# A change to a kernel

A Trainium2 kernel in Tile. Each change is traced through the code before it is run; then its result is given, and at the end why.

## The inputs

From the reference program:

~~~python
D_MODEL = 1024
BATCH = 1
SEQ = 512
DEPTH = 2
CHUNK = 64
N_MIXERS = 2
N_ATTN_LAYERS = (DEPTH + 1) // 2
N_REC_LAYERS = DEPTH // 2
N_HEADS = 16
HEAD_DIM = D_MODEL // N_HEADS
LEFT_CHUNKS = 8
BAND_CHUNKS = LEFT_CHUNKS + 1
BAND = BAND_CHUNKS * CHUNK
MAX_REL_DIST = 128
N_REL = 2 * MAX_REL_DIST + 1
NEG_INF = -1e30
D_RNN = D_MODEL
N_RG_BLOCKS = 8
RG_BLOCK = D_RNN // N_RG_BLOCKS
CONV_WIDTH = 4
RG_C = 8.0
D_FF = 4 * D_MODEL
RMS_EPS = 1e-6
kernel_name = "hybrid_chunk_attn_rglru_trunk"
_drawn_inputs = setup_inputs
def setup_inputs(seed: int = 0) -> dict:
    key = jax.random.key(seed)
    ks = jax.random.split(key, 20)
    nrm = lambda k, shape, s: jax.random.normal(k, shape, jnp.float32) * s
    x = jax.random.normal(ks[0], (BATCH, SEQ, D_MODEL), jnp.float32)
    norm_mix = 1.0 + nrm(ks[1], (DEPTH, D_MODEL), 0.05)
    norm_mlp = 1.0 + nrm(ks[2], (DEPTH, D_MODEL), 0.05)
    attn_w_qkv = nrm(ks[3], (N_ATTN_LAYERS, D_MODEL, 3 * D_MODEL), D_MODEL ** -0.5)
    attn_w_o = nrm(ks[4], (N_ATTN_LAYERS, D_MODEL, D_MODEL), D_MODEL ** -0.5)
    attn_rel_bias = nrm(ks[5], (N_ATTN_LAYERS, N_HEADS, N_REL), 0.2)
    rec_w_in = nrm(ks[6], (N_REC_LAYERS, D_MODEL, 2 * D_RNN), D_MODEL ** -0.5)
    rec_b_in = nrm(ks[7], (N_REC_LAYERS, 2 * D_RNN), 0.02)
    rec_conv_w = nrm(ks[8], (N_REC_LAYERS, CONV_WIDTH, D_RNN), CONV_WIDTH ** -0.5)
    rec_conv_b = nrm(ks[9], (N_REC_LAYERS, D_RNN), 0.02)
    rec_w_ga = nrm(ks[10], (N_REC_LAYERS, N_RG_BLOCKS, RG_BLOCK, RG_BLOCK), RG_BLOCK ** -0.5)
    rec_b_ga = nrm(ks[11], (N_REC_LAYERS, N_RG_BLOCKS, RG_BLOCK), 0.02)
    rec_w_gx = nrm(ks[12], (N_REC_LAYERS, N_RG_BLOCKS, RG_BLOCK, RG_BLOCK), RG_BLOCK ** -0.5)
    rec_b_gx = nrm(ks[13], (N_REC_LAYERS, N_RG_BLOCKS, RG_BLOCK), 0.02)
    a0 = jax.random.uniform(ks[14], (N_REC_LAYERS, D_RNN), jnp.float32, 0.81, 0.998)
    s0 = a0 ** (1.0 / RG_C)
    rec_a_param = jnp.log(s0) - jnp.log1p(-s0)
    rec_w_o = nrm(ks[15], (N_REC_LAYERS, D_RNN, D_MODEL), D_RNN ** -0.5)
    rec_b_o = nrm(ks[16], (N_REC_LAYERS, D_MODEL), 0.02)
    mlp_w1 = nrm(ks[17], (DEPTH, D_MODEL, D_FF), D_MODEL ** -0.5)
    mlp_w2 = nrm(ks[18], (DEPTH, D_FF, D_MODEL), D_FF ** -0.5)
    norm_final = 1.0 + nrm(ks[19], (D_MODEL,), 0.05)
    return {"x": x, "norm_mix": norm_mix, "norm_mlp": norm_mlp,
            "attn_w_qkv": attn_w_qkv, "attn_w_o": attn_w_o, "attn_rel_bias": attn_rel_bias,
            "rec_w_in": rec_w_in, "rec_b_in": rec_b_in, "rec_conv_w": rec_conv_w,
            "rec_conv_b": rec_conv_b, "rec_w_ga": rec_w_ga, "rec_b_ga": rec_b_ga,
            "rec_w_gx": rec_w_gx, "rec_b_gx": rec_b_gx, "rec_a_param": rec_a_param,
            "rec_w_o": rec_w_o, "rec_b_o": rec_b_o,
            "mlp_w1": mlp_w1, "mlp_w2": mlp_w2, "norm_final": norm_final}
def setup_inputs(seed=0):
    import zlib
    import numpy as np
    out = dict(_drawn_inputs(seed))
    spreads = {}
    factors = {'rec_b_ga': 34.979, 'rec_b_gx': 8.0, 'rec_b_o': 4.962}
    for name, (base, spread) in spreads.items():
        noise = np.random.default_rng([zlib.crc32(name.encode()), seed]).standard_normal(out[name].shape)
        drawn = base * np.exp(spread * noise) if base else spread * noise
        out[name] = __import__('jax').numpy.asarray(drawn.astype(out[name].dtype))
    for name, factor in factors.items():
        out[name] = (out[name] * factor).astype(out[name].dtype)
    return out
~~~

## The kernel

This version passes the check below.

~~~python
from contextlib import ExitStack
import numpy as np
import concourse.bass as bass
import concourse.tile as tile
from concourse import mybir
from concourse._compat import with_exitstack
from concourse.masks import make_identity
F32 = mybir.dt.float32
F32R = mybir.dt.float32r
AF = mybir.ActivationFunctionType
ALU = mybir.AluOpType
P = 128
T = 512
D = 1024
KT = D // P
NH = 16
HD = 64
DFF = 4096
U = 256
EPS = 1e-6
NEG = -1e30
C_MIX0, C_MLP0, C_MIX1, C_MLP1, C_FIN = 0, 8, 16, 24, 32
C_BIN, C_CW, C_CB, C_BGA, C_BGX, C_AP, C_BO = 40, 56, 88, 96, 104, 112, 120
def f(ap):
    return ap.bitcast(F32)
@with_exitstack
def trunk(ctx: ExitStack, tc: tile.TileContext, xT, cols, win, wqkv, wo, rwin, rga, rgx, rwo, w1, w2, out):
    nc = tc.nc
    V, S, G, PE = nc.vector, nc.scalar, nc.gpsimd, nc.tensor
    per = ctx.enter_context(tc.tile_pool(name="per", bufs=1))
    wraw = ctx.enter_context(tc.tile_pool(name="wraw", bufs=3))
    wsp = ctx.enter_context(tc.tile_pool(name="wsp", bufs=5))
    wk = ctx.enter_context(tc.tile_pool(name="wk", bufs=2))
    ps = ctx.enter_context(tc.tile_pool(name="ps", bufs=4, space=bass.MemoryType.PSUM))
    def mmp(name):
        return ps.tile([P, T], F32, name=name, tag="mm")
    def atp(name):
        return ps.tile([P, T], F32, name=name, tag="at")
    cst = per.tile([P, P], F32, name="cst")
    hT = [per.tile([P, T], F32, name=f"hT{k}") for k in range(KT)]
    hnH = [per.tile([P, T], F32R, name=f"hnH{k}") for k in range(KT)]
    hnL = [per.tile([P, T], F32R, name=f"hnL{k}") for k in range(KT)]
    ident = per.tile([P, P], F32, name="ident")
    ones = per.tile([P, P], F32, name="ones")
    epsb = per.tile([P, 1], F32, name="epsb")
    nc.scalar.dma_start(cst, cols)
    for k in range(KT):
        nc.sync.dma_start(hT[k], xT[k * P : (k + 1) * P, :])
    make_identity(nc, ident)
    G.memset(ones, 1.0)
    G.memset(epsb, EPS)
    plan = []
    state = {"next": 0, "ready": []}
    AHEAD = 4
    HK = 4
    def fetch():
        i = state["next"]
        state["next"] += 1
        src, r0, c0 = plan[i]
        raw = wraw.tile([P, HK, U], F32, name=f"wr{i}", tag="wr")
        H = wsp.tile([P, HK, U], F32R, name=f"wh{i}", tag="wh")
        L = wsp.tile([P, HK, U], F32R, name=f"wl{i}", tag="wl")
        nc.sync.dma_start(raw, src[r0 : r0 + HK * P, c0 : c0 + U].rearrange("(k p) c -> p k c", p=P))
        S.copy(H, raw)
        V.tensor_sub(L, raw, f(H))
        state["ready"].append((H, L))
    def want(n=2):
        while len(state["ready"]) < n + AHEAD and state["next"] < len(plan):
            fetch()
        got = [state["ready"].pop(0) for _ in range(n)]
        return (lambda k, c: got[k // HK][0][:, k % HK, c]), (lambda k, c: got[k // HK][1][:, k % HK, c])
    def add(src, r0, c0, nk):
        for h in range(0, nk, HK):
            plan.append((src, r0 + h * P, c0))
    for g in range(4):
        for part in range(3):
            add(wqkv, 0, part * D + g * U, KT)
        if g % 2 == 1:
            for u in range(4):
                add(wo, (g // 2) * 512, u * U, 4)
    def add_mlp(layer):
        a = [(w1[layer], 0, g * D + u * U, KT) for g in range(4) for u in range(4)]
        b = [(w2[layer], g * D, u * U, KT) for g in range(4) for u in range(4)]
        seq = a[:4]
        for i in range(12):
            seq += [a[4 + i], b[i]]
        for s_ in seq + b[12:]:
            add(*s_)
    add_mlp(0)
    for u in range(8):
        add(rwin, 0, u * U, KT)
    for u in range(4):
        add(rwo, 0, u * U, KT)
    add_mlp(1)
    def mm3(acc, WH, WL, XH, XL, start, stop):
        PE.matmul(acc, WH, XL, start=start, stop=False)
        PE.matmul(acc, WH, XH, start=False, stop=False)
        PE.matmul(acc, WL, XH, start=False, stop=stop)
    class Norm:
        def __init__(self, name, gain):
            self.name, self.gain, self.acc = name, gain, None
        def feed(self, k, split=True):
            if split:
                g = cst[:, self.gain + k : self.gain + k + 1]
                S.activation(hnH[k], hT[k], AF.Copy, scale=g)
                V.scalar_tensor_tensor(hnL[k], hT[k], g, f(hnH[k]), ALU.mult, ALU.subtract)
            if self.acc is None:
                self.acc = wk.tile([P, T], F32, name=f"{self.name}acc", tag="nacc")
                S.activation(self.acc, hT[k], AF.Square)
            else:
                sq = wk.tile([P, T], F32, name=f"{self.name}sq{k}", tag="nsq")
                S.activation(sq, hT[k], AF.Square)
                V.tensor_add(self.acc, self.acc, sq)
        def rstd(self):
            acc = mmp(f"{self.name}ss")
            PE.matmul(acc, ones, self.acc, start=True, stop=True)
            std = wk.tile([P, T], F32, name=f"{self.name}std", tag="nstd", bufs=1)
            S.activation(std, acc, AF.Sqrt, bias=epsb, scale=1.0 / D)
            r = wk.tile([P, T], F32, name=f"{self.name}r", tag="nr")
            V.reciprocal(r, std)
            return r
    n0 = Norm("n0", C_MIX0)
    for k in range(KT):
        n0.feed(k)
    r0 = n0.rstd()
    rt = wk.tile([P, 4], F32, name="rt", bufs=1)
    rps = mmp("rps")
    for t in range(4):
        PE.matmul(rps[:, 2 * t : 2 * t + 2], n0.acc[:, t * P : (t + 1) * P], ones[:, 0:2], start=True, stop=True)
    S.activation(rt, rps[:, 0:8:2], AF.Sqrt, bias=epsb, scale=1.0 / D)
    V.reciprocal(rt, rt)
    nm1 = Norm("nm1", C_MLP0)
    with ExitStack() as actx:
        ab = actx.enter_context(tc.tile_pool(name="ab", bufs=1))
        a2 = actx.enter_context(tc.tile_pool(name="a2", bufs=2))
        oHL = {}
        for g in range(4):
            bias = ab.tile([P, 4, T], F32, name=f"bias{g}", tag="bias")
            nc.scalar.dma_start(bias[:, :, 2 * P :], win[4 * g : 4 * g + 4].rearrange("h p j -> p h j"))
            for h in range(4):
                G.tensor_copy(bias[:, h, 0 : 2 * P], bias[:, h, 2 * P : 2 * P + 1].to_broadcast([P, 2 * P]))
            G.memset(bias[0:HD, :, T - HD :], NEG)
            q, kk = {}, {}
            WH, WL = want()
            for j in range(2):
                acc = mmp(f"q{g}{j}")
                c = slice(j * P, (j + 1) * P)
                for k in range(KT):
                    mm3(acc, WH(k, c), WL(k, c), hnH[k], hnL[k], k == 0, k == KT - 1)
                tmp = a2.tile([P, T], F32, name=f"tq{g}{j}", tag="tmp")
                V.scalar_tensor_tensor(tmp, acc, HD**-0.5, r0, ALU.mult, ALU.mult)
                for hh in range(2):
                    own = slice(hh * HD, (hh + 1) * HD)
                    oth = slice((1 - hh) * HD, (2 - hh) * HD)
                    qt_ = ab.tile([P, T], F32R, name=f"q{g}{j}{hh}", tag=f"q{hh}", bufs=2)
                    S.copy(qt_[own], tmp[own])
                    V.tensor_sub(qt_[oth], tmp[own], f(qt_[own]))
                    q[j, hh] = qt_
            WH, WL = want()
            for j in range(2):
                acc = mmp(f"k{g}{j}")
                c = slice(j * P, (j + 1) * P)
                for k in range(KT):
                    mm3(acc, WH(k, c), WL(k, c), hnH[k], hnL[k], k == 0, k == KT - 1)
                tmp = a2.tile([P, T], F32, name=f"tk{g}{j}", tag="tmp")
                V.tensor_mul(tmp, acc, r0)
                for hh in range(2):
                    own = slice(hh * HD, (hh + 1) * HD)
                    oth = slice((1 - hh) * HD, (2 - hh) * HD)
                    kh = ab.tile([P, T], F32R, name=f"kh{g}{j}{hh}", tag=f"kh{hh}", bufs=2)
                    kl = ab.tile([P, T], F32R, name=f"kl{g}{j}{hh}", tag=f"kl{hh}", bufs=2)
                    S.copy(kh[own], tmp[own])
                    V.tensor_copy(kh[oth], tmp[own])
                    V.tensor_sub(kl[own], tmp[own], f(kh[own]))
                    V.tensor_copy(kl[oth], f(kl[own]))
                    kk[j, hh] = (kh, kl)
            WH, WL = want()
            vt = ab.tile([P, 4, 2, 4, HD], F32R, name=f"v{g}", tag="v", bufs=2)
            for t in range(4):
                acc = mmp(f"v{g}{t}")
                ts_ = slice(t * P, (t + 1) * P)
                for k in range(KT):
                    mm3(acc[:, :U], hnH[k][:, ts_], hnL[k][:, ts_], WH(k, slice(0, U)), WL(k, slice(0, U)), k == 0, k == KT - 1)
                av = acc[:, :U].rearrange("p (j h d) -> p j h d", j=2, h=2)
                for hh in range(2):
                    S.activation(vt[:, t, :, 3 * hh, :], av[:, :, hh, :], AF.Copy, scale=rt[:, t : t + 1])
                    V.scalar_tensor_tensor(
                        vt[:, t, :, 1 + hh, :], av[:, :, hh, :], rt[:, t : t + 1],
                        f(vt[:, t, :, 3 * hh, :]), ALU.mult, ALU.subtract,
                    )
            seg = [0, P, 3 * P, 6 * P]
            for j in range(2):
                o = a2.tile([P, T], F32, name=f"o{g}{j}", tag="o", bufs=1)
                for hh in range(2):
                    nm = f"{g}{j}{hh}"
                    kh, kl = kk[j, hh]
                    s0, s1, s2 = atp(f"s0{nm}"), atp(f"s1{nm}"), atp(f"s2{nm}")
                    sc = [s0[:, 0:P], s0[:, P : 3 * P], s1[:, : 3 * P], s2]
                    pt = a2.tile([P, 10 * P], F32, name=f"p{nm}", tag="p")
                    mx = a2.tile([P, 4], F32, name=f"mx{nm}", tag="mx")
                    sm = a2.tile([P, 4], F32, name=f"sm{nm}", tag="sm")
                    for t in range(4):
                        n = (t + 1) * P
                        PE.matmul(sc[t], q[j, hh][:, t * P : n], kl[:, :n], start=True, stop=False)
                        PE.matmul(sc[t], q[j, hh][:, t * P : n], kh[:, :n], start=False, stop=True)
                        V.tensor_tensor_reduce(
                            out=pt[:, seg[t] : seg[t] + n], in0=sc[t], in1=bias[:, 2 * j + hh, T - n :],
                            scale=1.0, scalar=-3.0e38, op0=ALU.add, op1=ALU.max, accum_out=mx[:, t : t + 1],
                        )
                    V.tensor_scalar(mx, mx, -1.0, None, ALU.mult)
                    for t in range(4):
                        n = (t + 1) * P
                        S.activation(
                            pt[:, seg[t] : seg[t] + n], pt[:, seg[t] : seg[t] + n], AF.Exp,
                            bias=mx[:, t : t + 1], accum_out=sm[:, t : t + 1],
                        )
                    V.reciprocal(sm, sm)
                    for t in range(4):
                        n = (t + 1) * P
                        V.tensor_scalar(pt[:, seg[t] : seg[t] + n], pt[:, seg[t] : seg[t] + n], sm[:, t : t + 1], None, ALU.mult)
                    x0, x1, x2 = atp(f"x0{nm}"), atp(f"x1{nm}"), atp(f"x2{nm}")
                    dst = {}
                    for t in range(4):
                        dst[0, t] = (x0, t * P)
                        if t >= 1:
                            dst[1, t] = (x1, (t - 1) * P)
                        if t >= 2:
                            dst[2, t] = (x2, (t - 2) * P)
                    dst[3, 3] = (x1, 3 * P)
                    for kt in range(4):
                        for t in range(kt, 4):
                            b, c = dst[kt, t]
                            PE.transpose(b[:, c : c + P], pt[:, seg[t] + kt * P : seg[t] + (kt + 1) * P], ident)
                    pH = a2.tile([P, 10 * P], F32R, name=f"pH{nm}", tag="pH")
                    pL = a2.tile([P, 10 * P], F32R, name=f"pL{nm}", tag="pL")
                    for b, c, n in ((x0, 0, T), (x1, T, T), (x2, 2 * T, 2 * P)):
                        S.copy(pH[:, c : c + n], b[:, :n])
                        V.tensor_sub(pL[:, c : c + n], b[:, :n], f(pH[:, c : c + n]))
                    pseg = [(0, 512), (512, 384), (1024, 256), (896, 128)]
                    oa = mmp(f"oa{nm}")
                    for kt in range(4):
                        c, n = pseg[kt]
                        vv = vt[:, kt, j, 2 * hh : 2 * hh + 2, :].rearrange("p s d -> p (s d)")
                        PE.matmul(oa[:, T - n :], vv, pL[:, c : c + n], start=kt == 0, stop=False)
                        PE.matmul(oa[:, T - n :], vv, pH[:, c : c + n], start=False, stop=kt == 3)
                    own = slice(hh * HD, (hh + 1) * HD)
                    oth = slice((1 - hh) * HD, (2 - hh) * HD)
                    ax = a2.tile([P, T], F32, name=f"ax{nm}", tag="ax", bufs=1)
                    S.copy(ax[own], oa[oth])
                    V.tensor_add(o[own], oa[own], ax[own])
                oH = ab.tile([P, T], F32R, name=f"oH{g}{j}", tag="oH", bufs=4)
                oL = ab.tile([P, T], F32R, name=f"oL{g}{j}", tag="oL", bufs=4)
                S.copy(oH, o)
                V.tensor_sub(oL, o, f(oH))
                oHL[2 * g + j] = (oH, oL)
            if g % 2 == 1:
                for u in range(4):
                    WH, WL = want(1)
                    for i in range(2):
                        m = 2 * u + i
                        acc = mmp(f"wo{g}{m}")
                        c = slice(i * P, (i + 1) * P)
                        for k in range(4):
                            oH, oL = oHL[4 * (g // 2) + k]
                            mm3(acc, WH(k, c), WL(k, c), oH, oL, k == 0, k == 3)
                        V.tensor_add(hT[m], acc, hT[m])
                        if g == 3:
                            nm1.feed(m)
    def mlp(ly, norm, nxt):
        r = norm.rstd()
        with tc.tile_pool(name=f"z{ly}", bufs=2) as zp:
            z = {}
            def up(g, u):
                WH, WL = want()
                for i in range(2):
                    fi = 2 * u + i
                    acc = mmp(f"u{ly}{g}{fi}")
                    c = slice(i * P, (i + 1) * P)
                    for k in range(KT):
                        mm3(acc, WH(k, c), WL(k, c), hnH[k], hnL[k], k == 0, k == KT - 1)
                    t1 = zp.tile([P, T], F32, name=f"t1{ly}{g}{fi}", tag="t1")
                    V.scalar_tensor_tensor(t1, acc, 0.0, r, ALU.max, ALU.mult)
                    t2 = zp.tile([P, T], F32, name=f"t2{ly}{g}{fi}", tag="t2")
                    S.activation(t2, t1, AF.Square)
                    zH = zp.tile([P, T], F32R, name=f"zH{ly}{g}{fi}", tag=f"zH{fi}")
                    zL = zp.tile([P, T], F32R, name=f"zL{ly}{g}{fi}", tag=f"zL{fi}")
                    V.tensor_copy(zH, t2)
                    V.tensor_sub(zL, t2, f(zH))
                    z[g, fi] = (zH, zL)
            def down(g, u):
                WH, WL = want()
                for i in range(2):
                    m = 2 * u + i
                    acc = mmp(f"d{ly}{g}{m}")
                    c = slice(i * P, (i + 1) * P)
                    for k in range(KT):
                        zH, zL = z[g, k]
                        mm3(acc, WH(k, c), WL(k, c), zH, zL, k == 0, k == KT - 1)
                    V.tensor_add(hT[m], acc, hT[m])
                    if g == 3:
                        nxt(m)
            for u in range(4):
                up(0, u)
            for g in range(3):
                for u in range(4):
                    up(g + 1, u)
                    down(g, u)
            for u in range(4):
                down(3, u)
    n1 = Norm("n1", C_MIX1)
    mlp(0, nm1, n1.feed)
    nm2 = Norm("nm2", C_MLP1)
    rr = n1.rstd()
    with ExitStack() as rctx:
        rb = rctx.enter_context(tc.tile_pool(name="rb", bufs=1))
        r2 = rctx.enter_context(tc.tile_pool(name="r2", bufs=2))
        ap = cst[:, C_AP : C_AP + KT]
        e = rb.tile([P, KT], F32, name="spe")
        ng = rb.tile([P, KT], F32, name="spn")
        zz = rb.tile([P, KT], F32, name="spz")
        z2 = rb.tile([P, KT], F32, name="spz2")
        sp4 = rb.tile([P, KT], F32, name="sp4")
        V.tensor_scalar(ng, ap, -1.0, None, ALU.mult)
        V.tensor_tensor(e, ap, ng, ALU.max)
        S.activation(e, e, AF.Exp, scale=-1.0)
        V.tensor_scalar(zz, e, 2.0, None, ALU.add)
        V.reciprocal(zz, zz)
        V.tensor_mul(zz, zz, e)
        V.tensor_mul(z2, zz, zz)
        V.tensor_scalar(sp4, z2, 1.0 / 17.0, 1.0 / 15.0, ALU.mult, ALU.add)
        for c in (13.0, 11.0, 9.0, 7.0, 5.0, 3.0, 1.0):
            V.tensor_mul(sp4, sp4, z2)
            V.tensor_scalar(sp4, sp4, 1.0 / c, None, ALU.add)
        V.tensor_mul(sp4, sp4, zz)
        V.tensor_scalar(ng, ng, 0.0, 4.0, ALU.max, ALU.mult)
        V.scalar_tensor_tensor(sp4, sp4, 8.0, ng, ALU.mult, ALU.add)
        t2s, ixc, hs = {}, {}, {}
        for u in range(4):
            graw = r2.tile([P, 2, 2, P], F32, name=f"graw{u}", tag="graw", bufs=1)
            gH = r2.tile([P, 2, 2, P], F32R, name=f"gH{u}", tag="gH")
            gL = r2.tile([P, 2, 2, P], F32R, name=f"gL{u}", tag="gL")
            for n, src in enumerate((rga, rgx)):
                nc.scalar.dma_start(graw[:, n], src[2 * u : 2 * u + 2].rearrange("n c e -> c n e"))
            S.copy(gH, graw)
            V.tensor_sub(gL, graw, f(gH))
            WH, WL = want()
            for i in range(2):
                c = 2 * u + i
                acc = mmp(f"xb{c}")
                cc = slice(i * P, (i + 1) * P)
                for k in range(KT):
                    mm3(acc, WH(k, cc), WL(k, cc), hnH[k], hnL[k], k == 0, k == KT - 1)
                xp = r2.tile([P, T + 4], F32, name=f"xp{c}", tag="xp")
                V.tensor_mul(xp[:, 3 : T + 3], acc, rr)
                G.memset(xp[:, 0:3], 0.0)
                S.activation(xp[:, 3 : T + 3], xp[:, 3 : T + 3], AF.Identity, bias=cst[:, C_BIN + c : C_BIN + c + 1])
                xc = r2.tile([P, T], F32, name=f"xc{c}", tag="xc")
                S.activation(
                    xc, xp[:, 0:T], AF.Identity, bias=cst[:, C_CB + c : C_CB + c + 1], scale=cst[:, C_CW + c : C_CW + c + 1]
                )
                for tap in range(1, 4):
                    w = cst[:, C_CW + 8 * tap + c : C_CW + 8 * tap + c + 1]
                    V.scalar_tensor_tensor(xc, xp[:, tap : tap + T], w, xc, ALU.mult, ALU.add)
                xcH = r2.tile([P, T], F32R, name=f"xcH{c}", tag="xcH")
                xcL = r2.tile([P, T], F32R, name=f"xcL{c}", tag="xcL")
                S.copy(xcH, xc)
                V.tensor_sub(xcL, xc, f(xcH))
                ga, gx = atp(f"ga{c}"), atp(f"gx{c}")
                mm3(ga, gH[:, 0, i], gL[:, 0, i], xcH, xcL, True, True)
                mm3(gx, gH[:, 1, i], gL[:, 1, i], xcH, xcL, True, True)
                t2 = rb.tile([P, T], F32, name=f"rt2{c}")
                ig = rb.tile([P, T], F32, name=f"ig{c}")
                S.activation(t2, ga, AF.Sigmoid, bias=cst[:, C_BGA + c : C_BGA + c + 1])
                S.activation(ig, gx, AF.Sigmoid, bias=cst[:, C_BGX + c : C_BGX + c + 1])
                S.activation(t2, t2, AF.Tanh, scale=sp4[:, c : c + 1])
                V.scalar_tensor_tensor(ig, ig, 2.0, xc, ALU.mult, ALU.mult)
                t2s[c], ixc[c] = t2, ig
        for c in range(KT):
            t2 = t2s[c]
            qv = r2.tile([P, T], F32, name=f"qv{c}", tag="qv", bufs=1)
            V.tensor_scalar(qv, t2, 1.0, None, ALU.add)
            V.reciprocal(qv, qv)
            sq = r2.tile([P, T], F32, name=f"sqt{c}", tag="sqt", bufs=1)
            S.activation(sq, t2, AF.Sqrt)
            V.scalar_tensor_tensor(t2, t2, 1.0, qv, ALU.subtract, ALU.mult, reverse0=True)
            G.tensor_mul(sq, sq, qv)
            G.tensor_mul(ixc[c], sq, ixc[c])
            V.tensor_tensor_scan(ixc[c], t2, ixc[c], 0.0, ALU.mult, ALU.add)
            hs[c] = ixc[c]
        gHs, gLs = {}, {}
        for u in range(4):
            WH, WL = want()
            for i in range(2):
                c = 2 * u + i
                acc = mmp(f"yb{c}")
                cc = slice(i * P, (i + 1) * P)
                for k in range(KT):
                    mm3(acc, WH(k, cc), WL(k, cc), hnH[k], hnL[k], k == 0, k == KT - 1)
                y = r2.tile([P, T], F32, name=f"y{c}", tag="xc")
                V.tensor_mul(y, acc, rr)
                S.activation(y, y, AF.Gelu_apprx_tanh, bias=cst[:, C_BIN + KT + c : C_BIN + KT + c + 1])
                V.tensor_mul(y, y, hs[c])
                gHs[c] = rb.tile([P, T], F32R, name=f"gdH{c}")
                gLs[c] = rb.tile([P, T], F32R, name=f"gdL{c}")
                S.copy(gHs[c], y)
                V.tensor_sub(gLs[c], y, f(gHs[c]))
        for u in range(4):
            WH, WL = want()
            for i in range(2):
                m = 2 * u + i
                acc = mmp(f"ro{m}")
                cc = slice(i * P, (i + 1) * P)
                for k in range(KT):
                    mm3(acc, WH(k, cc), WL(k, cc), gHs[k], gLs[k], k == 0, k == KT - 1)
                V.scalar_tensor_tensor(hT[m], acc, cst[:, C_BO + m : C_BO + m + 1], hT[m], ALU.add, ALU.add)
                nm2.feed(m)
    nf = Norm("nf", C_FIN)
    mlp(1, nm2, lambda m: nf.feed(m, split=False))
    rf = nf.rstd()
    fin = ctx.enter_context(tc.tile_pool(name="fin", bufs=4))
    for k in range(KT):
        ot = fin.tile([P, T], F32, name=f"ot{k}", tag="ot")
        V.scalar_tensor_tensor(ot, hT[k], cst[:, C_FIN + k : C_FIN + k + 1], rf, ALU.mult, ALU.mult)
        nc.sync.dma_start(out[k * P : (k + 1) * P, :], ot)
def kernel(**inputs):
    import concourse.bacc as _bacc
    from concourse.bass_utils import run_bass_kernel_spmd as _run
    a = {k: np.asarray(v) for k, v in inputs.items()}
    def col(v):
        return v.reshape(-1, P).T
    cols = np.concatenate(
        [col(a["norm_mix"][0]), col(a["norm_mlp"][0]), col(a["norm_mix"][1]), col(a["norm_mlp"][1]),
         col(a["norm_final"]), col(a["rec_b_in"][0]), col(a["rec_conv_w"][0]), col(a["rec_conv_b"][0]),
         col(a["rec_b_ga"][0]), col(a["rec_b_gx"][0]), col(a["rec_a_param"][0]), col(a["rec_b_o"][0])],
        axis=1,
    )
    rel = np.clip(P + np.arange(P)[:, None] - np.arange(2 * P)[None, :], -P, P) + P
    win = a["attn_rel_bias"][0][:, rel]
    arrs = {
        "xT": a["x"][0].T, "cols": cols, "win": win, "wqkv": a["attn_w_qkv"][0], "wo": a["attn_w_o"][0],
        "rwin": a["rec_w_in"][0], "rga": a["rec_w_ga"][0], "rgx": a["rec_w_gx"][0], "rwo": a["rec_w_o"][0],
        "w1": a["mlp_w1"], "w2": a["mlp_w2"],
    }
    nc = _bacc.Bacc("TRN2", target_bir_lowering=False, num_devices=1, dynamic_dma_scratch_size=1024)
    arrays, args = {}, []
    for name, v in arrs.items():
        v = np.ascontiguousarray(v)
        arrays[f"in_{name}"] = v
        args.append(nc.dram_tensor(f"in_{name}", v.shape, mybir.dt.from_np(v.dtype), kind="ExternalInput").ap())
    args.append(nc.dram_tensor("out_0", (D, T), F32, kind="ExternalOutput").ap())
    with tile.TileContext(nc) as tc:
        trunk(tc, *args)
    r = _run(nc, [arrays], core_ids=[0])
    return np.ascontiguousarray(r.results[0]["out_0"].T)[None]
~~~

## The check

Each version is built for the chip and then run in the instruction-level simulator with its race detector on. The run must end, and the outputs must be finite and agree with the reference within bounds. A version can fail by a data race, a semaphore race, a deadlock, NaN or inf, wrong values, a read of memory that it has not written, or a refusal by the build. The simulator fills memory that was never written with NaN and refuses most reads of bytes that still belong to an earlier tile. Tile gives a tile its slot at its first write; tiles of one tag take their slots in the order in which the code first writes them, while other ready work may be reordered; a deadlock over slots is found when the kernel is built.

## Change 1, to the kernel above

~~~diff
--- before.py
+++ after.py
@@ -19,6 +19,7 @@
 U = 256
 EPS = 1e-6
 NEG = -1e30
+FILL = 2.5
 C_MIX0, C_MLP0, C_MIX1, C_MLP1, C_FIN = 0, 8, 16, 24, 32
 C_BIN, C_CW, C_CB, C_BGA, C_BGX, C_AP, C_BO = 40, 56, 88, 96, 104, 112, 120
 def f(ap):
@@ -52,32 +53,44 @@
     plan = []
     state = {"next": 0, "ready": []}
     AHEAD = 4
-    HK = 4
     def fetch():
         i = state["next"]
         state["next"] += 1
-        src, r0, c0 = plan[i]
-        raw = wraw.tile([P, HK, U], F32, name=f"wr{i}", tag="wr")
-        H = wsp.tile([P, HK, U], F32R, name=f"wh{i}", tag="wh")
-        L = wsp.tile([P, HK, U], F32R, name=f"wl{i}", tag="wl")
-        nc.sync.dma_start(raw, src[r0 : r0 + HK * P, c0 : c0 + U].rearrange("(k p) c -> p k c", p=P))
+        nk, srcs = plan[i]
+        raw = wraw.tile([P, 1024], F32, name=f"wr{i}", tag="wr")
+        H = wsp.tile([P, 1024], F32R, name=f"wh{i}", tag="wh")
+        L = wsp.tile([P, 1024], F32R, name=f"wl{i}", tag="wl")
+        rv = raw.rearrange("p (k c) -> p k c", k=nk)
+        c0 = 0
+        for src in srcs:
+            n = src.shape[1]
+            nc.sync.dma_start(rv[:, :, c0 : c0 + n], src.rearrange("(k p) c -> p k c", p=P))
+            c0 += n
         S.copy(H, raw)
         V.tensor_sub(L, raw, f(H))
-        state["ready"].append((H, L))
-    def want(n=2):
+        state["ready"].append((nk, H.rearrange("p (k c) -> p k c", k=nk), L.rearrange("p (k c) -> p k c", k=nk)))
+    def want(n):
         while len(state["ready"]) < n + AHEAD and state["next"] < len(plan):
             fetch()
         got = [state["ready"].pop(0) for _ in range(n)]
-        return (lambda k, c: got[k // HK][0][:, k % HK, c]), (lambda k, c: got[k // HK][1][:, k % HK, c])
+        nk = got[0][0]
+        return (lambda k, c: got[k // nk][1][:, k % nk, c]), (lambda k, c: got[k // nk][2][:, k % nk, c])
     def add(src, r0, c0, nk):
-        for h in range(0, nk, HK):
-            plan.append((src, r0 + h * P, c0))
-    for g in range(4):
-        for part in range(3):
-            add(wqkv, 0, part * D + g * U, KT)
-        if g % 2 == 1:
-            for u in range(4):
-                add(wo, (g // 2) * 512, u * U, 4)
+        for h in range(0, nk, 4):
+            plan.append((4, [src[r0 + h * P : r0 + (h + 4) * P, c0 : c0 + U]]))
+    for k in range(0, KT, 2):
+        plan.append((2, [wqkv[k * P : (k + 2) * P, part * D : part * D + U] for part in range(2)]))
+    add(wqkv, 0, 2 * D, KT)
+    for g in range(1, 4):
+        for p in (2 * g, 2 * g + 1):
+            for part in range(2):
+                plan.append((KT, [wqkv[:, part * D + p * P : part * D + (p + 1) * P]]))
+        add(wqkv, 0, 2 * D + g * U, KT)
+    for u in range(4):
+        add(wo, 0, u * U, 4)
+    for r in (4, 6):
+        for u in range(2):
+            plan.append((2, [wo[r * P : (r + 2) * P, u * T : (u + 1) * T]]))
     def add_mlp(layer):
         a = [(w1[layer], 0, g * D + u * U, KT) for g in range(4) for u in range(4)]
         b = [(w2[layer], g * D, u * U, KT) for g in range(4) for u in range(4)]
@@ -112,7 +125,7 @@
                 S.activation(sq, hT[k], AF.Square)
                 V.tensor_add(self.acc, self.acc, sq)
         def rstd(self):
-            acc = mmp(f"{self.name}ss")
+            acc = atp(f"{self.name}ss")
             PE.matmul(acc, ones, self.acc, start=True, stop=True)
             std = wk.tile([P, T], F32, name=f"{self.name}std", tag="nstd", bufs=1)
             S.activation(std, acc, AF.Sqrt, bias=epsb, scale=1.0 / D)
@@ -122,162 +135,219 @@
     n0 = Norm("n0", C_MIX0)
     for k in range(KT):
         n0.feed(k)
-    r0 = n0.rstd()
-    rt = wk.tile([P, 4], F32, name="rt", bufs=1)
-    rps = mmp("rps")
-    for t in range(4):
-        PE.matmul(rps[:, 2 * t : 2 * t + 2], n0.acc[:, t * P : (t + 1) * P], ones[:, 0:2], start=True, stop=True)
-    S.activation(rt, rps[:, 0:8:2], AF.Sqrt, bias=epsb, scale=1.0 / D)
-    V.reciprocal(rt, rt)
     nm1 = Norm("nm1", C_MLP0)
     with ExitStack() as actx:
         ab = actx.enter_context(tc.tile_pool(name="ab", bufs=1))
         a2 = actx.enter_context(tc.tile_pool(name="a2", bufs=2))
-        oHL = {}
-        for g in range(4):
-            bias = ab.tile([P, 4, T], F32, name=f"bias{g}", tag="bias")
-            nc.scalar.dma_start(bias[:, :, 2 * P :], win[4 * g : 4 * g + 4].rearrange("h p j -> p h j"))
+        q, kk, vt, biases, oHL, oT = {}, {}, {}, {}, {}, {}
+        HALF = (slice(0, HD), slice(HD, P))
+        def bias_of(g):
+            b = ab.tile([P, 4, T], F32, name=f"bias{g}", tag="bias")
+            nc.sync.dma_start(b[:, :, 2 * P :], win[4 * g : 4 * g + 4].rearrange("h p j -> p h j"))
             for h in range(4):
-                G.tensor_copy(bias[:, h, 0 : 2 * P], bias[:, h, 2 * P : 2 * P + 1].to_broadcast([P, 2 * P]))
-            G.memset(bias[0:HD, :, T - HD :], NEG)
-            q, kk = {}, {}
-            WH, WL = want()
-            for j in range(2):
-                acc = mmp(f"q{g}{j}")
-                c = slice(j * P, (j + 1) * P)
-                for k in range(KT):
-                    mm3(acc, WH(k, c), WL(k, c), hnH[k], hnL[k], k == 0, k == KT - 1)
-                tmp = a2.tile([P, T], F32, name=f"tq{g}{j}", tag="tmp")
-                V.scalar_tensor_tensor(tmp, acc, HD**-0.5, r0, ALU.mult, ALU.mult)
-                for hh in range(2):
-                    own = slice(hh * HD, (hh + 1) * HD)
-                    oth = slice((1 - hh) * HD, (2 - hh) * HD)
-                    qt_ = ab.tile([P, T], F32R, name=f"q{g}{j}{hh}", tag=f"q{hh}", bufs=2)
-                    S.copy(qt_[own], tmp[own])
-                    V.tensor_sub(qt_[oth], tmp[own], f(qt_[own]))
-                    q[j, hh] = qt_
-            WH, WL = want()
-            for j in range(2):
-                acc = mmp(f"k{g}{j}")
-                c = slice(j * P, (j + 1) * P)
-                for k in range(KT):
-                    mm3(acc, WH(k, c), WL(k, c), hnH[k], hnL[k], k == 0, k == KT - 1)
-                tmp = a2.tile([P, T], F32, name=f"tk{g}{j}", tag="tmp")
-                V.tensor_mul(tmp, acc, r0)
-                for hh in range(2):
-                    own = slice(hh * HD, (hh + 1) * HD)
-                    oth = slice((1 - hh) * HD, (2 - hh) * HD)
-                    kh = ab.tile([P, T], F32R, name=f"kh{g}{j}{hh}", tag=f"kh{hh}", bufs=2)
-                    kl = ab.tile([P, T], F32R, name=f"kl{g}{j}{hh}", tag=f"kl{hh}", bufs=2)
-                    S.copy(kh[own], tmp[own])
-                    V.tensor_copy(kh[oth], tmp[own])
-                    V.tensor_sub(kl[own], tmp[own], f(kh[own]))
-                    V.tensor_copy(kl[oth], f(kl[own]))
-                    kk[j, hh] = (kh, kl)
-            WH, WL = want()
-            vt = ab.tile([P, 4, 2, 4, HD], F32R, name=f"v{g}", tag="v", bufs=2)
+                G.tensor_copy(b[:, h, 0 : 2 * P], b[:, h, 2 * P : 2 * P + 1].to_broadcast([P, 2 * P]))
+            G.memset(b[0:HD, :, T - HD :], NEG)
+            biases[g] = b
+        def q_out(p, acc):
+            tmp = a2.tile([P, T], F32, name=f"tq{p}", tag="tmp")
+            V.scalar_tensor_tensor(tmp, acc, HD**-0.5, r0, ALU.mult, ALU.mult)
+            for hh in range(2):
+                own, oth = HALF[hh], HALF[1 - hh]
+                t_ = ab.tile([P, T], F32R, name=f"q{p}{hh}", tag=f"q{hh}", bufs=2)
+                S.copy(t_[own], tmp[own])
+                V.tensor_sub(t_[oth], tmp[own], f(t_[own]))
+                q[2 * p + hh] = t_
+        def k_out(p, acc):
+            tmp = a2.tile([P, T], F32, name=f"tk{p}", tag="tmp")
+            V.tensor_mul(tmp, acc, r0)
+            for hh in range(2):
+                own, oth = HALF[hh], HALF[1 - hh]
+                kh = ab.tile([P, T], F32R, name=f"kh{p}{hh}", tag=f"kh{hh}", bufs=2)
+                kl = ab.tile([P, T], F32R, name=f"kl{p}{hh}", tag=f"kl{hh}", bufs=2)
+                S.copy(kh[own], tmp[own])
+                V.tensor_sub(kl[own], tmp[own], f(kh[own]))
+                nc.sync.dma_start(f(kh[oth]), f(kh[own]))
+                nc.sync.dma_start(f(kl[oth]), f(kl[own]))
+                kk[2 * p + hh] = (kh, kl)
+        def qk_steps(p, out_):
+            WH, WL = want(1)
+            acc = mmp(f"qk{p}{out_.__name__}")
+            c = slice(0, P)
+            for k in range(KT):
+                mm3(acc, WH(k, c), WL(k, c), hnH[k], hnL[k], k == 0, k == KT - 1)
+                yield 0.64
+            out_(p, acc)
+        def v_steps(g, psum):
+            WH, WL = want(2)
+            v = ab.tile([P, 4, 2, 4, HD], F32R, name=f"v{g}", tag="v", bufs=2)
+            vt[g] = v
+            c = slice(0, U)
             for t in range(4):
-                acc = mmp(f"v{g}{t}")
+                acc = psum(f"v{g}{t}")
                 ts_ = slice(t * P, (t + 1) * P)
                 for k in range(KT):
-                    mm3(acc[:, :U], hnH[k][:, ts_], hnL[k][:, ts_], WH(k, slice(0, U)), WL(k, slice(0, U)), k == 0, k == KT - 1)
+                    mm3(acc[:, :U], hnH[k][:, ts_], hnL[k][:, ts_], WH(k, c), WL(k, c), k == 0, k == KT - 1)
+                    yield 0.32
                 av = acc[:, :U].rearrange("p (j h d) -> p j h d", j=2, h=2)
                 for hh in range(2):
-                    S.activation(vt[:, t, :, 3 * hh, :], av[:, :, hh, :], AF.Copy, scale=rt[:, t : t + 1])
+                    S.activation(v[:, t, :, 3 * hh, :], av[:, :, hh, :], AF.Copy, scale=rt[:, t : t + 1])
                     V.scalar_tensor_tensor(
-                        vt[:, t, :, 1 + hh, :], av[:, :, hh, :], rt[:, t : t + 1],
-                        f(vt[:, t, :, 3 * hh, :]), ALU.mult, ALU.subtract,
+                        v[:, t, :, 1 + hh, :], av[:, :, hh, :], rt[:, t : t + 1],
+                        f(v[:, t, :, 3 * hh, :]), ALU.mult, ALU.subtract,
                     )
-            seg = [0, P, 3 * P, 6 * P]
-            for j in range(2):
-                o = a2.tile([P, T], F32, name=f"o{g}{j}", tag="o", bufs=1)
-                for hh in range(2):
-                    nm = f"{g}{j}{hh}"
-                    kh, kl = kk[j, hh]
-                    s0, s1, s2 = atp(f"s0{nm}"), atp(f"s1{nm}"), atp(f"s2{nm}")
-                    sc = [s0[:, 0:P], s0[:, P : 3 * P], s1[:, : 3 * P], s2]
-                    pt = a2.tile([P, 10 * P], F32, name=f"p{nm}", tag="p")
-                    mx = a2.tile([P, 4], F32, name=f"mx{nm}", tag="mx")
-                    sm = a2.tile([P, 4], F32, name=f"sm{nm}", tag="sm")
-                    for t in range(4):
-                        n = (t + 1) * P
-                        PE.matmul(sc[t], q[j, hh][:, t * P : n], kl[:, :n], start=True, stop=False)
-                        PE.matmul(sc[t], q[j, hh][:, t * P : n], kh[:, :n], start=False, stop=True)
-                        V.tensor_tensor_reduce(
-                            out=pt[:, seg[t] : seg[t] + n], in0=sc[t], in1=bias[:, 2 * j + hh, T - n :],
-                            scale=1.0, scalar=-3.0e38, op0=ALU.add, op1=ALU.max, accum_out=mx[:, t : t + 1],
-                        )
-                    V.tensor_scalar(mx, mx, -1.0, None, ALU.mult)
-                    for t in range(4):
-                        n = (t + 1) * P
-                        S.activation(
-                            pt[:, seg[t] : seg[t] + n], pt[:, seg[t] : seg[t] + n], AF.Exp,
-                            bias=mx[:, t : t + 1], accum_out=sm[:, t : t + 1],
-                        )
-                    V.reciprocal(sm, sm)
-                    for t in range(4):
-                        n = (t + 1) * P
-                        V.tensor_scalar(pt[:, seg[t] : seg[t] + n], pt[:, seg[t] : seg[t] + n], sm[:, t : t + 1], None, ALU.mult)
-                    x0, x1, x2 = atp(f"x0{nm}"), atp(f"x1{nm}"), atp(f"x2{nm}")
-                    dst = {}
-                    for t in range(4):
-                        dst[0, t] = (x0, t * P)
-                        if t >= 1:
-                            dst[1, t] = (x1, (t - 1) * P)
-                        if t >= 2:
-                            dst[2, t] = (x2, (t - 2) * P)
-                    dst[3, 3] = (x1, 3 * P)
-                    for kt in range(4):
-                        for t in range(kt, 4):
-                            b, c = dst[kt, t]
-                            PE.transpose(b[:, c : c + P], pt[:, seg[t] + kt * P : seg[t] + (kt + 1) * P], ident)
-                    pH = a2.tile([P, 10 * P], F32R, name=f"pH{nm}", tag="pH")
-                    pL = a2.tile([P, 10 * P], F32R, name=f"pL{nm}", tag="pL")
-                    for b, c, n in ((x0, 0, T), (x1, T, T), (x2, 2 * T, 2 * P)):
-                        S.copy(pH[:, c : c + n], b[:, :n])
-                        V.tensor_sub(pL[:, c : c + n], b[:, :n], f(pH[:, c : c + n]))
-                    pseg = [(0, 512), (512, 384), (1024, 256), (896, 128)]
-                    oa = mmp(f"oa{nm}")
-                    for kt in range(4):
-                        c, n = pseg[kt]
-                        vv = vt[:, kt, j, 2 * hh : 2 * hh + 2, :].rearrange("p s d -> p (s d)")
-                        PE.matmul(oa[:, T - n :], vv, pL[:, c : c + n], start=kt == 0, stop=False)
-                        PE.matmul(oa[:, T - n :], vv, pH[:, c : c + n], start=False, stop=kt == 3)
-                    own = slice(hh * HD, (hh + 1) * HD)
-                    oth = slice((1 - hh) * HD, (2 - hh) * HD)
-                    ax = a2.tile([P, T], F32, name=f"ax{nm}", tag="ax", bufs=1)
-                    S.copy(ax[own], oa[oth])
-                    V.tensor_add(o[own], oa[own], ax[own])
-                oH = ab.tile([P, T], F32R, name=f"oH{g}{j}", tag="oH", bufs=4)
-                oL = ab.tile([P, T], F32R, name=f"oL{g}{j}", tag="oL", bufs=4)
-                S.copy(oH, o)
-                V.tensor_sub(oL, o, f(oH))
-                oHL[2 * g + j] = (oH, oL)
-            if g % 2 == 1:
-                for u in range(4):
-                    WH, WL = want(1)
-                    for i in range(2):
-                        m = 2 * u + i
-                        acc = mmp(f"wo{g}{m}")
-                        c = slice(i * P, (i + 1) * P)
-                        for k in range(4):
-                            oH, oL = oHL[4 * (g // 2) + k]
-                            mm3(acc, WH(k, c), WL(k, c), oH, oL, k == 0, k == 3)
-                        V.tensor_add(hT[m], acc, hT[m])
-                        if g == 3:
-                            nm1.feed(m)
+        def wo_steps(pairs, ncols, last):
+            for u in range(D // ncols):
+                WH, WL = want(1)
+                for i in range(ncols // P):
+                    m = u * (ncols // P) + i
+                    acc = mmp(f"wo{pairs[0]}{m}")
+                    c = slice(i * P, (i + 1) * P)
+                    for n, p in enumerate(pairs):
+                        mm3(acc, WH(n, c), WL(n, c), *oHL[p], n == 0, n == len(pairs) - 1)
+                        yield 0.64
+                    V.tensor_add(hT[m], acc, hT[m])
+                    if last:
+                        nm1.feed(m)
+        seg = [0, P, 3 * P, 6 * P]
+        pseg = [(0, 512), (512, 384), (1024, 256), (896, 128)]
+        pts, pHL = {}, {}
+        def score(h):
+            kh, kl = kk[h]
+            s0, s1, s2 = atp(f"s0{h}"), atp(f"s1{h}"), atp(f"s2{h}")
+            sc = [s0[:, 0:P], s0[:, P : 3 * P], s1[:, : 3 * P], s2]
+            pt = a2.tile([P, 10 * P], F32, name=f"p{h}", tag="p")
+            mx = a2.tile([P, 4], F32, name=f"mx{h}", tag="mx")
+            sm = a2.tile([P, 4], F32, name=f"sm{h}", tag="sm")
+            b = biases[h // 4]
+            for t in range(4):
+                n = (t + 1) * P
+                PE.matmul(sc[t], q[h][:, t * P : n], kl[:, :n], start=True, stop=False)
+                PE.matmul(sc[t], q[h][:, t * P : n], kh[:, :n], start=False, stop=True)
+                V.tensor_tensor_reduce(
+                    out=pt[:, seg[t] : seg[t] + n], in0=sc[t], in1=b[:, h % 4, T - n :],
+                    scale=1.0, scalar=-3.0e38, op0=ALU.add, op1=ALU.max, accum_out=mx[:, t : t + 1],
+                )
+            V.tensor_scalar(mx, mx, -1.0, None, ALU.mult)
+            for t in range(4):
+                n = (t + 1) * P
+                S.activation(
+                    pt[:, seg[t] : seg[t] + n], pt[:, seg[t] : seg[t] + n], AF.Exp,
+                    bias=mx[:, t : t + 1], accum_out=sm[:, t : t + 1],
+                )
+            V.reciprocal(sm, sm)
+            for t in range(4):
+                n = (t + 1) * P
+                V.tensor_scalar(pt[:, seg[t] : seg[t] + n], pt[:, seg[t] : seg[t] + n], sm[:, t : t + 1], None, ALU.mult)
+            pts[h] = pt
+        def turn(h):
+            pt = pts.pop(h)
+            x0, x1, x2 = atp(f"x0{h}"), atp(f"x1{h}"), atp(f"x2{h}")
+            dst = {(0, t): (x0, t * P) for t in range(4)}
+            dst.update({(1, t): (x1, (t - 1) * P) for t in range(1, 4)})
+            dst.update({(2, t): (x2, (t - 2) * P) for t in range(2, 4)})
+            dst[3, 3] = (x1, 3 * P)
+            for kt in (0, 1, 3, 2):
+                for t in range(kt, 4):
+                    b, c = dst[kt, t]
+                    PE.transpose(b[:, c : c + P], pt[:, seg[t] + kt * P : seg[t] + (kt + 1) * P], ident)
+            pH = a2.tile([P, 10 * P], F32R, name=f"pH{h}", tag="pH")
+            pL = a2.tile([P, 10 * P], F32R, name=f"pL{h}", tag="pL")
+            for b, c, n in ((x0, 0, T), (x1, T, T), (x2, 2 * T, 2 * P)):
+                S.copy(pH[:, c : c + n], b[:, :n])
+                V.tensor_sub(pL[:, c : c + n], b[:, :n], f(pH[:, c : c + n]))
+            pHL[h] = (pH, pL)
+        def weigh(h):
+            pH, pL = pHL.pop(h)
+            p, hh = h // 2, h % 2
+            oa = mmp(f"oa{h}")
+            for kt in range(4):
+                c, n = pseg[kt]
+                vv = vt[p // 2][:, kt, p % 2, 2 * hh : 2 * hh + 2, :].rearrange("p s d -> p (s d)")
+                PE.matmul(oa[:, T - n :], vv, pL[:, c : c + n], start=kt == 0, stop=False)
+                PE.matmul(oa[:, T - n :], vv, pH[:, c : c + n], start=False, stop=kt == 3)
+            own, oth = HALF[hh], HALF[1 - hh]
+            if hh == 0:
+                oT[p] = a2.tile([P, T], F32, name=f"o{p}", tag="o", bufs=1)
+            ax = a2.tile([P, T], F32, name=f"ax{h}", tag="ax", bufs=1)
+            S.copy(ax[own], oa[oth])
+            V.tensor_add(oT[p][own], oa[own], ax[own])
+            if hh == 1:
+                oH = ab.tile([P, T], F32R, name=f"oH{p}", tag="oH", bufs=4)
+                oL = ab.tile([P, T], F32R, name=f"oL{p}", tag="oL", bufs=4)
+                S.copy(oH, oT[p])
+                V.tensor_sub(oL, oT[p], f(oH))
+                oHL[p] = (oH, oL)
+        accs = [mmp(f"qk0{i}") for i in range(4)]
+        for k in range(KT):
+            if k % 2 == 0:
+                WH, WL = want(1)
+            for i in range(4):
+                c = slice(i * P, (i + 1) * P)
+                mm3(accs[i], WH(k % 2, c), WL(k % 2, c), hnH[k], hnL[k], k == 0, k == KT - 1)
+        r0 = n0.rstd()
+        rt = wk.tile([P, 4], F32, name="rt", bufs=1)
+        rps = atp("rps")
+        for t in range(4):
+            PE.matmul(rps[:, 2 * t : 2 * t + 2], n0.acc[:, t * P : (t + 1) * P], ones[:, 0:2], start=True, stop=True)
+        S.activation(rt, rps[:, 0:8:2], AF.Sqrt, bias=epsb, scale=1.0 / D)
+        V.reciprocal(rt, rt)
+        bias_of(0)
+        for i in range(2):
+            q_out(i, accs[i])
+            k_out(i, accs[2 + i])
+        queue = [("v0", v_steps(0, atp))]
+        for g in range(1, 4):
+            for p in (2 * g, 2 * g + 1):
+                queue += [(f"q{p}", qk_steps(p, q_out)), (f"k{p}", qk_steps(p, k_out))]
+            queue.append((f"v{g}", v_steps(g, mmp)))
+        queue += [("woA", wo_steps((0, 1, 2, 3), U, False)), ("woB", wo_steps((4, 5), T, False)), ("woC", wo_steps((6, 7), T, True))]
+        done = set()
+        credit = [0.0]
+        def step():
+            try:
+                credit[0] -= next(queue[0][1])
+            except StopIteration:
+                done.add(queue.pop(0)[0])
+        def fill(us, stop=None):
+            credit[0] += us
+            while credit[0] > 0 and queue and queue[0][0] != stop:
+                step()
+        def need(name):
+            while name not in done:
+                step()
+        need("v0")
+        for i in range(NH + 2):
+            hold = "woC" if i >= NH - 1 else None
+            if i < NH:
+                if i % 4 == 0 and i > 0:
+                    bias_of(i // 4)
+                if i >= 4:
+                    need(f"k{i // 2}")
+                score(i)
+            fill(FILL, "woC")
+            if 0 <= i - 1 < NH:
+                turn(i - 1)
+            fill(FILL, "woC")
+            if 0 <= i - 2 < NH:
+                need(f"v{(i - 2) // 4}")
+                weigh(i - 2)
+            fill(FILL, "woC")
+        need("woC")
     def mlp(ly, norm, nxt):
-        r = norm.rstd()
+        r = None
         with tc.tile_pool(name=f"z{ly}", bufs=2) as zp:
             z = {}
             def up(g, u):
-                WH, WL = want()
+                nonlocal r
+                WH, WL = want(2)
                 for i in range(2):
                     fi = 2 * u + i
                     acc = mmp(f"u{ly}{g}{fi}")
                     c = slice(i * P, (i + 1) * P)
                     for k in range(KT):
                         mm3(acc, WH(k, c), WL(k, c), hnH[k], hnL[k], k == 0, k == KT - 1)
+                    if r is None:
+                        r = norm.rstd()
                     t1 = zp.tile([P, T], F32, name=f"t1{ly}{g}{fi}", tag="t1")
                     V.scalar_tensor_tensor(t1, acc, 0.0, r, ALU.max, ALU.mult)
                     t2 = zp.tile([P, T], F32, name=f"t2{ly}{g}{fi}", tag="t2")
@@ -288,7 +358,7 @@
                     V.tensor_sub(zL, t2, f(zH))
                     z[g, fi] = (zH, zL)
             def down(g, u):
-                WH, WL = want()
+                WH, WL = want(2)
                 for i in range(2):
                     m = 2 * u + i
                     acc = mmp(f"d{ly}{g}{m}")
@@ -310,7 +380,7 @@
     n1 = Norm("n1", C_MIX1)
     mlp(0, nm1, n1.feed)
     nm2 = Norm("nm2", C_MLP1)
-    rr = n1.rstd()
+    rr = None
     with ExitStack() as rctx:
         rb = rctx.enter_context(tc.tile_pool(name="rb", bufs=1))
         r2 = rctx.enter_context(tc.tile_pool(name="r2", bufs=2))
@@ -343,7 +413,7 @@
                 nc.scalar.dma_start(graw[:, n], src[2 * u : 2 * u + 2].rearrange("n c e -> c n e"))
             S.copy(gH, graw)
             V.tensor_sub(gL, graw, f(gH))
-            WH, WL = want()
+            WH, WL = want(2)
             for i in range(2):
                 c = 2 * u + i
                 acc = mmp(f"xb{c}")
@@ -351,6 +421,8 @@
                 for k in range(KT):
                     mm3(acc, WH(k, cc), WL(k, cc), hnH[k], hnL[k], k == 0, k == KT - 1)
                 xp = r2.tile([P, T + 4], F32, name=f"xp{c}", tag="xp")
+                if rr is None:
+                    rr = n1.rstd()
                 V.tensor_mul(xp[:, 3 : T + 3], acc, rr)
                 G.memset(xp[:, 0:3], 0.0)
                 S.activation(xp[:, 3 : T + 3], xp[:, 3 : T + 3], AF.Identity, bias=cst[:, C_BIN + c : C_BIN + c + 1])
@@ -389,7 +461,7 @@
             hs[c] = ixc[c]
         gHs, gLs = {}, {}
         for u in range(4):
-            WH, WL = want()
+            WH, WL = want(2)
             for i in range(2):
                 c = 2 * u + i
                 acc = mmp(f"yb{c}")
@@ -405,7 +477,7 @@
                 S.copy(gHs[c], y)
                 V.tensor_sub(gLs[c], y, f(gHs[c]))
         for u in range(4):
-            WH, WL = want()
+            WH, WL = want(2)
             for i in range(2):
                 m = 2 * u + i
                 acc = mmp(f"ro{m}")
~~~

### Trace

1. Hunks in order.
- `FILL = 2.5` is a constant used by `fill`.
- `fetch`/`want`/`add`: raw, H and L become `[P, 1024]` tiles viewed as `(k c)` with a per-entry `nk`. Tags `wr` (3), `wh`, `wl` (5) keep 4 KiB each. The plan order is new for wqkv and wo.
- `rstd` moves from tag `mm` to tag `at`, and the `r0`/`rt` work moves later.
- Attention: closures `q_out`, `k_out`, `qk_steps`, `v_steps`, `wo_steps`, `score`, `turn` and `weigh`, with a generator queue drained by credit. Tags `q*`, `kh*`, `kl*`, `v` (2), `o`, `ax` (1), `oH`, `oL` (4), `bias` (1), PSUM `mm` (4), `at` (4). The `kh`/`kl` halves are copied by DMA.
- `mlp` and the recurrent block call `rstd` after the first accumulation and use `want(2)`.

2. Does the plan order match the consumption order? The first four entries are `(2, [q 256 cols, k 256 cols])`. Each view is `[P, 2, 512]`, and `want(1)` at k=0,2,4,6 reads `WH(k % 2, c)` with c = i*128. Columns 0..255 are q pairs 0,1 and 256..511 are k pairs 0,1, which matches `q_out(i, accs[i])` and `k_out(i, accs[2 + i])`. Next come two v0 entries with nk=4, taken by `want(2)`, where k//4 picks the tile. For g=1 the order is q2, k2, q3, k3 with nk=8 and 128 columns, then v1; the queue lists the same. The wo entries are four of `[4, 256]`, then `(r=4, u=0,1)`, then `(r=6, u=0,1)` of `[2, 512]`, as `wo_steps` takes them. Generators run only at the queue head, so the pops stay in order. The indices agree.

3. Are the DMAs into `kh[oth]` legal? The source `f(kh[own])` was written by `S.copy`, and `kl[own]` by `V.tensor_sub`. Source and destination are both F32 views with partition dim 0, so there is no cast on the sync queue. Tile orders them by tracked access, and `score` reads all 128 partitions after them. Nothing is wrong here.

4. PSUM for the opening: `accs` takes all four `mm` slots. `rstd` and `rps` use `atp`, and `v_steps(0, atp)` uses `at`. The readers of `accs` need `r0`, which comes from `at`, so there is no wait on `mm`. The `rps` columns 2t..2t+1 are single complete matmuls, so a later start clearing bits of finished columns leaves their data. The closing lines are `acc = atp(f"{self.name}ss")` and `rps = atp("rps")`.

5. The credit arithmetic. `need("v0")` spends 32*0.32 = 10.24. Each trip i adds 7.5. Work after v0 at the end of trip i is therefore about 7.5(i+1) - 10.24, overshooting by at most one step. A q or k item costs 5.12, a v item 10.24, woA 8*4*0.64 = 20.48, woB and woC 10.24 each. Cumulative ends: q2 5.12, k2 10.24, q3 15.36, k3 20.48, v1 30.72, q4 35.84, k4 40.96, q5 46.08, k5 51.2, v2 61.44, q6 66.56, k6 71.68, q7 76.8, k7 81.92, v3 92.16, woA 112.64.

6. Are `q`/`kh`/`kl` rewritten before their readers are traced? Pair p takes the slot of pair p-2, last read by `score(2p-3)`. q2 ends in trip 2 (needs score(1)). q3 ends in trip 3, after the first fill brings 14.76, so after score(3). q5 ends in trip 7 after score(7), and q7 in trip 11 after score(11). Every `need(f"k{i // 2}")` is met already: k2 is done before trip 4, k4 before 8, k6 before 12. For `v`, v2 writes in trip 8, after weigh(3) in trip 5; v3 writes in trip 12, after weigh(7) in trip 9. These rings hold.

7. `bias` has one slot. `bias_of(1)` at i=4 follows score(3) in the code, and score(4) follows `bias_of(1)`. The old readers come first, so this ring holds too.

8. Does `oH`/`oL` with `bufs=4` hold? Pairs 0..3 are written by weigh(1), (3), (5), (7), in trips 3, 5, 7, 9. Their last readers are woA, `mm3(acc, WH(n, c), WL(n, c), *oHL[p], ...)`, for every m from 0 to 7. woA starts at work 92.16, in trip 13. Pair 4 is written by weigh(9) in trip 11, so its `S.copy(oH, oT[p])` needs a slot that only woA's m=7 frees. The code places the writer ahead of the release; Tile may still run woA first if woA can proceed alone.

9. What backs up behind `oH4`? `oT[4]` is in tag `o`, `bufs=1`, and its readers are the copy to oH4 and the subtraction to oL4, both blocked. weigh(10), trip 12, first writes `oT[5]` by `V.tensor_add(oT[p][own], oa[own], ax[own])`; it needs the slot of `oT[4]`, so it is blocked. That add is the last reader of `oa10` and `ax10`, so PSUM tile `oa10` stays held. `ax` has one slot, so `ax11` cannot be written, and `oa11` stays held as well. `oa12` and `oa13` follow in the same way.

10. Can woA finish with what is left? The `mm` tag has four slots and its tiles are first written in code order. oa10 is in trip 12, oa11 in 13, oa12 in 14, and oa13 in 15 after two fills. At weigh(13) the work is 7.5*15 - 10.24 + 5 = 107.26, at most about 107.9. woA's m=7 begins at 92.16 + 7*2.56 = 110.08, reached in trip 16. The accumulator for m=7 therefore comes after oa13. With oa10..oa13 holding all four slots, m=7 has no slot.

11. The cycle: woA m=7 waits for an `mm` slot; oa10 waits for `oT[5]`; `oT[5]` waits for `oT[4]`'s release; that waits for oH4; and oH4 waits for a slot of pairs 0..3, all read by woA m=7. Reordering ready work cannot break it, since every member waits on a slot and first writes within a tag keep code order. Does anything force woA earlier? `need` is called only for k, v and finally woC, and the unused `hold` does nothing. No line closes it.

12. Remaining places. `turn` swaps kt 3 before 2; these transposes do not accumulate, and each target column block is written once. Late `rstd` in `mlp` reads `norm.acc` complete after all feeds, and `nonlocal r` is set before `t1` reads it. `rr` is set before `V.tensor_mul(xp...)`. None adds a fault.

13. Weighing. Indices, operands and values trace clean. The slot cycle over `oH`, `o` and `mm` follows from the fixed credit schedule, and the build meets it before any simulation. The forecast is a deadlock over tile slots.

Verdict before the run: it deadlocks (chance of passing: 8 in 100).

### Result

The version deadlocked.

~~~text
DeadlockException: Deadlock detected!
Tile oH4_1953 (needed by I-1955, InstTensorCopy from kernel.py::277) is waiting for a slot of tag 'oH' of pool 'ab' (bufs=4); all of that tag's slots are held by oH0_843, oH1_1151, oH2_1398, oH3_1706.
Tile o5_2103 (needed by I-2106, InstTensorTensor from kernel.py::273) is waiting for a slot of tag 'o' of pool 'a2' (bufs=1); all of that tag's slots are held by o4_1816.
Tile ax11_2258 (needed by I-2259, InstTensorCopy from kernel.py::272) is waiting for a slot of tag 'ax' of pool 'a2' (bufs=1); all of that tag's slots are held by ax10_2104.
Tile wh32_2540 (needed by I-2543, InstTensorCopy from kernel.py::69) is waiting for a slot of tag 'wh' of pool 'wsp' (bufs=5); all of that tag's slots are held by wh27_2034, wh28_2240, wh29_2339, wh30_2414, wh31_2485.
Tile wo06_2490 (needed by I-2491, InstMatmult from kernel.py::109) is waiting for a slot of tag 'mm' of pool 'ps' (bufs=4); all of that tag's slots are held by oa10_2094, oa11_2249, oa12_2357, oa13_2467.
Tile wr35_2701 (needed by I-2704, InstDMACopy from kernel.py::67) is waiting for a slot of tag 'wr' of pool 'wraw' (bufs=3); all of that tag's slots are held by wr32_2539, wr33_2590, wr34_2644.
If the tiles on a line above must be live at the same time, raise bufs= for their tag or give some of them another tag.
  line 523, in kernel: with tile.TileContext(nc) as tc:
~~~

## Trying a fix

Step 11 found this cycle: oH4 waits for oH0..oH3, o5 for o4, and wo06, the accumulator of woA's m=6, for oa10..oa13. Step 10 placed the stall at m=7; m=6 already meets it. woA must be traced whole before weigh(9) writes oH4.

~~~diff
--- before.py
+++ after.py
@@ -331,4 +331,6 @@
             if 0 <= i - 2 < NH:
                 need(f"v{(i - 2) // 4}")
+                if i == 11:
+                    need("woA")
                 weigh(i - 2)
             fill(FILL, "woC")
~~~

At trip 11 woA needs pairs 0..3, the last from weigh(7). The forced items are safe: q7 and k7 follow score(11), and v3 follows weigh(7). All readers of oH0..oH3 then precede oH4. Credit drops to about -35, so woB starts in trip 16, after weigh(11). No space is added. The remaining risk is a fault the deadlock hid, such as the DMA-written float32r halves of kh and kl. Chance of passing: 82 in 100.

The patched version passed the check.

The pass confirms that `need("woA")` at trip 11 breaks the slot cycle, and that neither the DMA-written halves of `kh` and `kl` nor another hidden fault fails the check; the patched version was not run on a chip. It cures the fault. It gives up spreading the rest of k7, v3 and woA over later fills, which stay empty until trip 16. The try's list of forced items is wrong about q7: 77.26 is due when `need("woA")` is called and q7 ends at 76.8, so the fill before it has finished q7. The try's "must be traced whole before weigh(9)" is also stricter than the cycle asks: only when `oa13` comes do the blocked `oa` tiles hold all four `mm` slots. Tracing woA before weigh(9) is enough, but it is not the only order without this cycle.

## Why change 1 failed

First writes of a tag keep the order of the code, and a slot returns only after the last use of its tile. The account of Tile under "The check" gives the first, and the message shows which tiles still hold the slots. So the last read of pairs 0 to 3 has to be reachable without anything that waits on the fifth `oH` tile. Before the change, `if g % 2 == 1:` ensured this: wo for pairs 0 to 3 was written in the code before group 2 made its first `oH` tile.

On a chip. The build stops while the instructions are being ordered, so no program exists and nothing reaches a chip.

The trace in hindsight. The forecast of a deadlock was right, and by the real cause. Steps 8 to 11 decided it. Step 11 is off by one accumulator: "woA m=7 waits for an `mm` slot". m=6 begins at 92.16 + 6*2.56 = 107.52, which is exactly the work spent when `weigh(13)` is reached, so m=6 is blocked first. Step 10 has the same slip in choosing m=7, though its 110.08 and trip 16 recount correctly. The first result settles that reordering does not free woA. The values that steps 2, 3 and 12 turn on were never computed in that version; the patched version keeps their lines and passed the check.

To carry over. When consumers of a fixed ring are moved into a deferred queue paced by credit, compute when the last reader of the oldest tiles is emitted and compare it with the first write of tile `bufs`+1. Then follow what that blocked write holds in other tags, PSUM included, to see whether the reader can still get its own slot.
